# A change to a kernel

A Trainium2 kernel in Tile. Each change is traced through the code before it is run; then its result is given, and at the end why.

## The inputs

From the reference program:

~~~python
D_MODEL = 1024
BATCH = 1
SEQ = 1024
DEPTH = 1
DEC_BATCH = 1
DEC_SEQ = 512
PAST_LEN = 128
M_HEADS = 4
M_HEAD_DIM = 256
M_WIDTH = M_HEADS * M_HEAD_DIM
M_CHUNK = 128
M_CONV = 3
A_PATTERNS = ((128, 1), (512, 4), (2048, 16))
N_GROUPS = 3
A_HEADS = 8
A_HEAD_DIM = 64
A_WIDTH = A_HEADS * A_HEAD_DIM
A_QBLOCK = 64
N_BUCKETS = 32
MAX_DISTANCE = 1024
EPS = 1e-6
N_BRANCHES = 2
IN_SPLITS = (2 * M_WIDTH, M_WIDTH, M_WIDTH, M_WIDTH, 2 * M_HEADS, 2 * M_HEADS,
             3 * N_GROUPS * A_WIDTH, A_WIDTH, N_BRANCHES * D_MODEL)
IN_COLS = sum(IN_SPLITS)
kernel_name = "hybrid_mlstm_dilated_attn_encoder"
_drawn_inputs = setup_inputs
def setup_inputs(seed: int = 0) -> dict:
    key = jax.random.key(seed)
    ks = jax.random.split(key, 14)
    f32 = jnp.float32
    nrm = lambda k_, shape: jax.random.normal(k_, shape, f32)
    return {
        "x_prompt": nrm(ks[0], (BATCH, SEQ, D_MODEL)),
        "x_sample": nrm(ks[1], (DEC_BATCH, DEC_SEQ, D_MODEL)),
        "pre_norm_w": 1.0 + 0.1 * nrm(ks[2], (DEPTH, D_MODEL)),
        "w_in": nrm(ks[3], (DEPTH, D_MODEL, IN_COLS)) * D_MODEL ** -0.5,
        "m_conv_w": nrm(ks[4], (DEPTH, M_CONV, 2 * M_WIDTH)) * M_CONV ** -0.5,
        "m_conv_b": 0.01 * nrm(ks[5], (DEPTH, 2 * M_WIDTH)),
        "m_igate_b": 0.1 * nrm(ks[6], (DEPTH, 2, M_HEADS)),
        "m_fgate_b": jnp.linspace(3.0, 6.0, M_HEADS, dtype=f32)[None, None, :] + 0.1 * nrm(ks[7], (DEPTH, 2, M_HEADS)),
        "m_head_norm_w": 1.0 + 0.1 * nrm(ks[8], (DEPTH, M_HEADS, M_HEAD_DIM)),
        "w_proj_m": nrm(ks[9], (DEPTH, M_WIDTH, D_MODEL)) * M_WIDTH ** -0.5,
        "w_proj_a": nrm(ks[10], (DEPTH, A_WIDTH, D_MODEL)) * A_WIDTH ** -0.5,
        "w_out": nrm(ks[11], (DEPTH, D_MODEL, D_MODEL)) * D_MODEL ** -0.5,
        "post_norm_w": 1.0 + 0.1 * nrm(ks[12], (DEPTH, D_MODEL)),
        "rel_bias_table": 0.5 * nrm(ks[13], (N_BUCKETS, N_GROUPS, A_HEADS)),
    }
def setup_inputs(seed=0):
    import zlib
    import numpy as np
    out = dict(_drawn_inputs(seed))
    spreads = {}
    factors = {'m_conv_b': 8.0, 'm_igate_b': 42.989}
    for name, (base, spread) in spreads.items():
        noise = np.random.default_rng([zlib.crc32(name.encode()), seed]).standard_normal(out[name].shape)
        drawn = base * np.exp(spread * noise) if base else spread * noise
        out[name] = __import__('jax').numpy.asarray(drawn.astype(out[name].dtype))
    for name, factor in factors.items():
        out[name] = (out[name] * factor).astype(out[name].dtype)
    return out
~~~

## The kernel

This version passes the check below. Parts that the changes do not touch are left out, as marked.

~~~python
import itertools
import math
from contextlib import ExitStack
import numpy as np
import concourse.bass as bass
import concourse.tile as tile
from concourse import mybir
from concourse.masks import make_identity
import concourse._compat as _compat
def _quiet(msg, *args, **kwargs):
    kwargs.pop("level", None)
_compat.warn_once_per_call_stack = _quiet
# ... lines 13 to 20 left out
P = 128
D = 1024
KT = D // P
BLK = 512
# ... lines 25 to 35 left out
VW = 322
# ... lines 37 to 39 left out
B11, T2, B21, T3, T1, T4, B22 = range(7)
# ... lines 41 to 54 left out
class Tokens:
    def __init__(self, dram, S, x, y, name):
        self.S, self.x, self.y, self.n, self.nblk, self.name = S, x, y, S // P, S // BLK, name
        t = lambda shape, what, dt=F32: dram.tile(shape, dt, name=f"{what}_{name}")
        self.qk = t([16, P, S], "qk")
        self.vs = t([2, S, D], "vs")
        self.G = t([8, P, S], "G")
        self.aqk = t([2, 24, P, S], "aqk")
        self.av = t([S, 1536], "av")
        self.az = t([4, P, S], "az")
        self.gt = t([2, 8, P, S], "gt")
        self.rw = t([8, S] if S == BLK else [8, self.n, 2, P], "rw")
        self.ym = t([12, P, S], "ym")
        self.og = t([3, 4, S, OW], "og")
class Rot:
    def __init__(self, net, bufs):
        self.net, self.at = net, 0
        self.bufs = [{F32R: b, F32: b.bitcast(F32)} for b in bufs]
        for i, b in enumerate(self.bufs):
            for x in b.values():
                net.owner[id(x)] = (self, i)
    def __call__(self, dt=F32):
        i = self.at % len(self.bufs)
        self.at += 1
        self.net.flush(lambda p: p[3] == (self, i))
        return self.bufs[i][dt]
class Unit:
    def __init__(self, srcs, make):
        self.srcs, self.make = srcs, make
class Fill:
    def __init__(self, net, units):
        self.net, self.units, self.gen = net, list(units), None
        self.srcs = [x for u in self.units for x in u.srcs]
        self.raws, self.ready, self.taken, self.base, self.ahead = [], [], 0, 0, 2
        self.rate = self.due = 0.0
        self.done = 0
    def load(self):
        more = 2
        while (len(self.ready) < min(self.base + len(self.net.wsplit), self.taken + self.ahead, len(self.srcs))
               and (more or len(self.ready) < self.taken)):
            more -= 1
            self.fetch(len(self.ready) + 1)
            self.ready.append(self.net.split_w(*self.raws[len(self.ready)]))
            self.fetch(len(self.ready) + 1)
    def fetch(self, n):
        while len(self.raws) < min(n, len(self.srcs)):
            self.raws.append(self.net.load_w(*self.srcs[len(self.raws)]))
    def weights(self, first=True):
        if first:
# ... lines 104 to 110 left out
    def stage(self, steps, shares):
        self.rate, self.due = steps / shares, float(self.done)
    def step(self):
        while self.gen is not None or self.units:
            if self.gen is None:
                self.gen = self.units.pop(0).make(self.weights)
            if next(self.gen, self) is not self:
                self.done += 1
# ... lines 119 to 121 left out
    def __call__(self, share):
        self.due += share * self.rate
        while self.done < round(self.due) and self.step():
            pass
    def until(self, done):
        assert self.done <= done
        while self.done < done:
            self.step()
class Net:
    def __init__(self, tc, a):
        self.tc, self.nc, self.a = tc, tc.nc, a
        self.clock = self.lag = 0
        self.pending, self.owner = [], {}
        self.defer, self.mixed, self.rows = False, set(), {}
        self.queued, self.pace = [], 1
# ... lines 137 to 148 stand in the diff
        else:
            (queue or self.nc.sync).dma_start(out, src)
    def flush(self, which):
        now = [p for p in self.pending if which(p)]
        self.pending = [p for p in self.pending if not which(p)]
        for _, _, x, _ in now:
            self.nc.sync.dma_start(*x)
    def tick(self):
        self.clock += 1
        for _ in range(min(self.pace, len(self.queued))):
            self.fetch(*self.queued.pop(0)[1])
        self.flush(lambda p: p[0] <= self.clock)
    def queue(self, group, *load):
        self.queued.append((group, load))
    def spread(self, rounds):
        self.pace = -(-len(self.queued) // rounds)
    def need(self, group):
        while any(g == group for g, _ in self.queued):
            self.fetch(*self.queued.pop(0)[1])
# ... lines 168 to 173 left out
    def load_w(self, src, kt=KT, cols=P):
        raw = self.wraw.pop(0)
        self.wraw.append(raw)
        self.nc.sync.dma_start(raw[:, :kt * cols], src)
        return raw, kt * cols
    def split_w(self, raw, n):
        nc = self.nc
        hi, lo = self.wsplit.pop(0)
        self.wsplit.append((hi, lo))
        self.splits = (nc.scalar.activation(hi[:, :n], raw[:, :n], AF.Copy),
                       nc.vector.tensor_sub(lo[:, :n], raw[:, :n], hi[:, :n].bitcast(F32)))
        return hi[:, :n], lo[:, :n]
    def root(self, xt, r, junk):
        nc = self.nc
        nc.scalar.activation(junk, xt, AF.Square, accum_out=r[:, 0:1])
        nc.gpsimd.tensor_scalar(r[:, 1:2], r[:, 0:1], 1.0 / D, EPS, op0=OP.mult, op1=OP.add)
        nc.gpsimd.tensor_tensor(r[:, 2:3], r[:, 1:2], self.mhalf, op=OP.pow)
        return r[:, 2:3]
    def norm(self, xt, r, junk, pw=None):
        r = self.root(xt, r, junk)
        if pw is None:
            return self.nc.vector.tensor_scalar(xt, xt, r, None, op0=OP.mult)
        return self.nc.vector.scalar_tensor_tensor(xt, xt, r, pw, op0=OP.mult, op1=OP.mult)
    def turn_in(self, parts, ps, out, k, w=None):
# ... lines 198 to 202 left out
        if w is None:
            end = nc.scalar.activation(hi, p, AF.Copy)
            nc.vector.tensor_sub(lo, p, hi.bitcast(F32))
        else:
            end = nc.scalar.activation(hi, p, AF.Copy, scale=w)
# ... lines 208 to 224 left out
    def bias_tables(self, sb, ps, dram):
# ... lines 226 to 231 left out
        for i, (g, _) in enumerate(CASES):
# ... lines 233 to 248 left out
    def combos(self, ps, H, xt, r, junk, pw, minus, again, diag):
# ... lines 250 to 253 left out
        terms = {B21: [(b0, plus)], B22: [(b1, plus)], T3: [(b1, plus), (a1, neg)],
                 T1: [(a0, plus)], T2: [(b1, plus)], T4: [(b0, plus), (b1, neg)]}
        def lead():
            ps_ = [ps.tile([P, BLK], F32, name="d") for _ in range(4)]
            for t in range(4):
                nc.vector.tensor_scalar(diag[t], self.ident, self.root(xt[0][t], r[t], junk), None, op0=OP.mult)
                for k in range(4):
                    nc.tensor.matmul(ps_[k][:, t * P:(t + 1) * P], a0[t][:, k * P:(k + 1) * P], diag[t], start=t == 0,
                                     stop=True, skip_group_check=True)
            for k in range(4):
                hi, lo, w = H[0][B11][:, k], H[1][B11][:, k], self.prew[:, k:k + 1]
                nc.scalar.activation(hi, ps_[k], AF.Copy, scale=w)
# ... lines 266 to 270 left out
        def sub(m):
            for t in range(4):
                if m == T1:
# ... lines 274 to 276 left out
        def put(m, k):
            if m == T4 and k == 0:
                again()
            p = ps.tile([P, BLK], F32, name="d")
            for t in range(4):
                for i, (x, one) in enumerate(terms[m]):
                    of, to = x[t][:, k * P:(k + 1) * P], p[:, t * P:(t + 1) * P]
                    if i == 0 and m not in (B21, B22):
                        nc.tensor.transpose(to, of, one)
                    else:
                        nc.tensor.matmul(to, of, one, start=t == i == 0, stop=True, skip_group_check=True)
            hi, lo = H[0][m][:, k], H[1][m][:, k]
            nc.scalar.activation(hi, p, AF.Copy)
            if m not in (B21, B22):
                self.low = nc.vector.tensor_sub(lo, p, hi.bitcast(F32))
                return None
            def rest():
                nc.tensor.matmul(p, minus, hi, start=False, stop=True, skip_group_check=True)
                nc.scalar.activation(lo, p, AF.Copy)
            return rest
        return lead, norm, sub, put
    def sums(self, wa, wb, s):
        nc = self.nc
        nc.vector.tensor_add(s[:, 0], wb[:, 0], wb[:, 1])
        nc.vector.tensor_sub(wb[:, 0], wa[:, 0], wb[:, 0])
        nc.vector.tensor_sub(s[:, 1], s[:, 0], wa[:, 0])
    def value_weights(self, sb):
        return [sb.tile([P, 2, 4 * VW], F32, name=x, bufs=1) for x in ("va", "vb", "vsum")]
    def value_group(self, g, T, H, sb, us, co, ps, late=None, begin=None, u3=None, more=None, turn=None):
        nc = self.nc
        store = nc.sync.dma_start
        N = 4 * VW
        place = lambda: [sb.tile([P, N], F32R, name=x, bufs=2) for x in ("vhi", "vlo")]
        if g:
            first, wa, wb, s = place(), *self.value_weights(sb)
            for kh in range(2):
                nc.sync.dma_start(wa[:, kh], self.a["w_vp"][g, 0, kh])
            for kh in range(2):
                nc.sync.dma_start(wb[:, kh], self.a["w_vp"][g, 1, kh])
        else:
            first, wa, wb, s, (lead, norm, sub, put) = begin
        def split(x, at=None, parts=1):
            hi, lo = at or place()
            with self.tc.high_priority():
                for i in range(parts):
                    c = slice(i * N // parts, (i + 1) * N // parts)
                    ends = (nc.scalar.activation(hi[:, c], x[:, c], AF.Copy),
# ... lines 324 to 331 stand in the diff
            for i in range(4):
                for j in range(4):
# ... lines 334 to 340 stand in the diff
            r = slice(blk * BLK + t * P, blk * BLK + (t + 1) * P)
            c0 = 2 * VW * g + VW * jc
            lo, hi = c0, c0 + VW
            if lo < 16:
                nc.scalar.activation(self.gates_of(T, blk * 4 + t), c[:, 0:16].rearrange("p (j h) -> p j h", h=4), AF.Copy)
            a0, a1 = max(lo, 16), min(hi, 16 + D)
            if a0 < a1:
                w = a1 - a0
                z = vz()
                x = c[:, a0 - c0:a1 - c0]
                nc.scalar.activation(z[:, 0, :w], x, AF.Copy)
                nc.vector.tensor_sub(z[:, 1, :w], x, z[:, 0, :w].bitcast(F32))
                store(T.vs[:, r, a0 - 16:a1 - 16].rearrange("a t c -> t a c"), z[:, :, :w].bitcast(F32))
            a0 = max(lo, 16 + D)
            if a0 < hi:
                store(T.av[r, a0 - 16 - D:hi - 16 - D], c[:, a0 - c0:])
        vz = lambda: (more.tile([P, 2, VW], F32R, name="vzm", bufs=2) if more and next(turn) > 2 else
                      co.tile([P, 2, VW], F32R, name="vz", bufs=3))
        tile_ = lambda name, bufs: (us if name[:2] == "u2" else co).tile([P, VW], F32, name=name, bufs=bufs)
        u2 = [tile_(("u2", "u2b")[g % 2], 4) for _ in range(4)]
        add = nc.vector.tensor_add
        if g == 0:
            lead()
            w11, low = split(wa[:, 0], first, 2), []
            def with_m1():
# ... lines 366 to 374 left out
                low.append(last.ins)
                rest = [put(B21, 0)]
                yield
                for k in range(1, 4):
                    rest.append(put(B21, k))
                    rest.pop(0)()
                rest.pop(0)()
                yield
            def with_m2():
                rest = [put(B22, 0), put(B22, 1)]
                yield
                rest += [put(B22, 2), put(B22, 3)]
                rest.pop(0)(), rest.pop(0)()
                yield
                put(T3, 0)
                rest.pop(0)(), rest.pop(0)()
                put(T3, 1)
                yield
                put(T3, 2), put(T3, 3)
                low.append(self.low.ins)
                yield
            def with_m7():
                put(T1, 0), put(T1, 1)
                yield
                put(T1, 2), put(T1, 3)
                with self.tc.issue_after(low[1]):
                    sub(T2)
                yield
                put(T2, 0), put(T2, 1)
                yield
                put(T2, 2), put(T2, 3)
                low.append(self.low.ins)
                yield
            def with_m6():
                for k in range(4):
                    put(T4, k)
                    yield
            m1 = product(B11, w11, with_m1(), True)
            for t in range(4):
                nc.scalar.activation(u2[t], m1[t][:, :VW], AF.Copy)
            w12 = split(wa[:, 1])
            with self.tc.issue_after(low[0]):
                self.sums(wa, wb, s)
            m2 = product(B21, w12, with_m2())
            held = []
            for t in range(4):
                held.append(tile_("u2b", 4))
                add(held[t], u2[t], m2[t][:, :VW])
            with self.tc.issue_after(low[0]):
                sub(T1)
            m7 = product(T3, split(wb[:, 0]), with_m7())
            for t in range(4):
                add(u3[t], u2[t], m7[t][:, :VW])
            with self.tc.issue_after(low[1]):
                s2 = split(s[:, 1])
            m6 = product(T2, s2, with_m6())
            with self.tc.issue_after(low[2]):
                nc.vector.tensor_sub(s[:, 1], wa[:, 1], s[:, 1])
            for t in range(4):
                add(u2[t], u2[t], m6[t][:, :VW])
# ... lines 435 to 493 stand in the diff
        with self.tc.high_priority():
            self.nc.scalar.activation(hi[:, :n], x, AF.Copy)
            self.split_end = self.nc.vector.tensor_sub(lo[:, :n], x, hi[:, :n].bitcast(F32))
        return [(hi[:, i].rearrange("p (k c) -> p k c", c=P), lo[:, i].rearrange("p (k c) -> p k c", c=P))
# ... lines 498 to 504 stand in the diff
            with self.tc.high_priority():
                last = self.nc.sync.dma_start(w, self.a["w_in"][u].rearrange("p (a c) -> p a c", a=2))
            ws.append(w)
        at = [sb.tile([P, 2, 2, BLK], F32R, name="phla", bufs=2) for _ in range(2)]
        a1 = self.pair_split(ws[0], at[0])
        s = sb.tile([P, 2, BLK], F32, name="psum_w", bufs=2)
        self.nc.gpsimd.tensor_add(s[:, 0], ws[1][:, 0], ws[1][:, 1])
        self.nc.gpsimd.tensor_sub(s[:, 1], s[:, 0], ws[0][:, 0])
        s12 = self.pair_split(s, at[1])
        self.nc.gpsimd.tensor_sub(ws[1][:, 0], ws[0][:, 0], ws[1][:, 0])
# ... lines 515 to 547 stand in the diff
        cw = self.cw[:, u]
        nc.gpsimd.memset(raw[:, 0:1], 0.0)
        nc.gpsimd.memset(raw[:, S + 1:S + 2], 0.0)
        y, th = w(), w()
        nc.scalar.activation(y, raw[:, 0:S], AF.Identity, scale=cw[:, 0:1], bias=cw[:, 3:4])
        for i in (1, 2):
            nc.vector.scalar_tensor_tensor(y, raw[:, i:i + S], cw[:, i:i + 1], y, op0=OP.mult, op1=OP.add)
        nc.scalar.activation(th, y, AF.Tanh, scale=1.0 if u < U_MK else 16.0)
        nc.vector.scalar_tensor_tensor(y, th, 1.0, y, op0=OP.add, op1=OP.mult)
        self.put(("qk", T.S, u), T.qk[u], y, y)
    def silu(self, c, g, w):
        nc = self.nc
        th = w()
        nc.scalar.activation(th, c, AF.Tanh, scale=0.5)
        if g is None:
            g = th
            nc.vector.scalar_tensor_tensor(g, th, 1.0, c, op0=OP.add, op1=OP.mult)
        else:
            nc.vector.scalar_tensor_tensor(g, th, 1.0, g, op0=OP.add, op1=OP.mult)
        return g
    def gated(self, T, i, g):
        nc = self.nc
        nc.scalar.activation(g, g, AF.Copy, scale=self.hnw[:, i:i + 1])
        self.put(("G", T.S, i), T.G[i], g, g, nc.scalar)
    def att_unit(self, j, c, T, w):
# ... lines 573 to 581 left out
        for h, l, x in parts:
            nc.scalar.activation(h, x, AF.Copy, scale=1.0 if keys else 0.125)
# ... lines 584 to 586 left out
    def short_input(self, ps, xt):
        nc = self.nc
        self.hT = [[self.take(f"H{2 * q + i}").rearrange("p (k t) -> p k t", k=4) for i in range(2)] for q in range(2)]
# ... lines 590 to 595 left out
    def unit(self, u, use):
        def make(weights):
            w = weights()
            ps = self.ps_d.tile([P, BLK], F32, name="dense")
            for k in range(KT):
                c = slice(k * P, (k + 1) * P)
                h = self.hT[k // 4]
                self.mm3(ps, (w[0][:, c], w[1][:, c]), (h[0][:, k % 4], h[1][:, k % 4]), k == 0, k == KT - 1)
# ... lines 604 to 607 left out
    def value_unit(self, u, T):
# ... lines 609 to 611 left out
        def make(weights):
            w = [[x.rearrange("p (k c) -> p k c", c=W) for x in weights(kh == 0)] for kh in range(2)]
            for t in range(T.n):
                ps = self.ps_d.tile([P, BLK], F32, name="dense")
                ts = slice(t * P, (t + 1) * P)
                for k in range(KT):
                    wh, wl = w[k // 4]
                    hi, lo = self.hT[k // 4]
                    self.mm3(ps[:, :W], (hi[:, k % 4, ts], lo[:, k % 4, ts]), (wh[:, k % 4], wl[:, k % 4]), k == 0,
# ... lines 621 to 625 left out
        def put(t, ts, ps):
            if u == 0:
                nc.scalar.activation(self.gates_of(T, t), ps[:, 256:VG].rearrange("p (j h) -> p j h", h=4), AF.Copy)
            if u < 4:
                of = self.sw(F32R)
                z = of.rearrange("p (a c) -> p a c", a=2)
                nc.scalar.activation(z[:, 0], ps[:, :256], AF.Copy)
                nc.vector.tensor_sub(z[:, 1], ps[:, :256], z[:, 0].bitcast(F32))
                self.put(("vs", T.S, u), T.vs[:, ts, 256 * u:256 * u + 256].rearrange("a t c -> t a c"), z.bitcast(F32), of)
            else:
                z = self.sw()
                nc.scalar.activation(z[:, :256], ps[:, :256], AF.Copy)
                self.put(("av", T.S, u - 4), T.av[ts, 256 * (u - 4):256 * (u - 3)], z[:, :256], z)
        return Unit(srcs, make)
    def short_units(self, T):
# ... lines 641 to 643 left out
        def conv(u):
            def use(p):
                self.sg()
                nc.scalar.activation(self.sraw[:, 1:1 + BLK], p, AF.Copy)
# ... lines 648 to 653 left out
        def o_unit(i):
            def use(p):
                self.gated(T, i, self.silu(p, kept.pop(i), w))
# ... lines 657 to 690 left out
    def lanes(self, T, sb, bank):
# ... lines 692 to 703 left out
        nc.vector.tensor_scalar(u1, e, 1.0, None, op0=OP.add)
# ... lines 705 to 714 left out
        nc.vector.tensor_tensor_scan(bc, one, lf, 0.0, op0=OP.mult, op1=OP.add)
        u = li
        nc.vector.tensor_sub(u, li, bc)
        nc.vector.tensor_tensor_scan(cm, zero, u, NEG, op0=OP.add, op1=OP.max)
# ... lines 719 to 735 left out
        nc.vector.tensor_tensor_scan(flat(ma), flat(row[:, 0]), flat(row[:, 1]), 0.0, op0=OP.add, op1=OP.max)
# ... lines 737 to 770 left out
    def ml_load(self, T, h):
# ... lines 772 to 782 left out
        for i, x in enumerate([both[0][:, :1032], both[0][:, 1032:]] if S == BLK else both):
# ... lines 784 to 789 left out
            v.append(x)
        return {"q": q, "k": k, "v": v, "C": [None, None]}
    def mlstm(self, T, fill, steps, first, banks, lead, after, beside=()):
# ... lines 793 to 795 left out
        head, made, turns, rws = {0: first}, {}, {}, {}
        beside = iter(beside)
        self.lag = 2 if n > 4 else 3
        with ExitStack() as stack:
# ... lines 800 to 803 left out
            spare = {b: bank[b]() for b in banks}
            psum = lambda b: spare.pop(b, None) if b in spare else bank[b]()
# ... lines 806 to 813 left out
            def prepare(h):
# ... lines 815 to 817 left out
                for c0 in range(0, n, 4):
# ... lines 819 to 823 left out
                    nc.scalar.activation(st[h % 2][:, c0:c0 + 4], p, AF.Copy)
                    yield
                    for c in (c0, c0 + 2):
# ... lines 827 to 831 left out
                        nc.scalar.activation(kT[:, :, cs], p.rearrange("p (a x) d -> p a (x d)", a=2), AF.Copy)
# ... lines 833 to 840 left out
            def front(k):
# ... lines 842 to 856 left out
                nc.scalar.activation(sch, rm, AF.Copy)
                nc.gpsimd.tensor_sub(scl, rm, sch.bitcast(F32))
                m = made[k] = {"rw": rw, "sc": (sch, scl), "fl": flc}
                if i > 0:
# ... lines 861 to 864 left out
                    nc.scalar.activation(qh, qw, AF.Copy)
                    nc.gpsimd.tensor_sub(ql, qw, qh.bitcast(F32))
                    m["q"] = (qh, ql)
                if i < n - 1:
# ... lines 869 to 871 left out
                    nc.scalar.activation(kh, kc, AF.Copy, scale=wsc)
                    nc.vector.scalar_tensor_tensor(kl, kc, wsc, kh.bitcast(F32), op0=OP.mult, op1=OP.subtract)
                    m["k"] = (kh, kl)
            def core(k):
                h, i, d = rounds[k]
                x, m = head[h], made.pop(k)
# ... lines 878 to 883 left out
                C = x["C"]
# ... lines 885 to 893 left out
                if i > 0:
                    qh, ql = m["q"]
                    _, ch, cl = C[d]
# ... lines 897 to 1023 left out
    def mlstm_short(self, T, fill, steps, first, banks, lead, after, beside=()):
# ... lines 1025 to 1027 left out
        head, made, turns, ms, sums = {0: first}, {}, {}, {}, {}
        beside = iter(beside)
        self.lag = 3
        with ExitStack() as stack:
# ... lines 1032 to 1080 left out
            def core(k, d):
# ... lines 1082 to 1089 left out
                if d == 0:
                    sums[k] = sb.tile([P, 8], F32, name="r", bufs=3), sb.tile([P, 256], F32, name="hs")
# ... lines 1092 to 1221 left out
        tiles, later = [], self.later
# ... lines 1223 to 1293 left out
    def attend(self, T, fill, steps, first, banks, outs, after=None, beside=None, at=()):
        nc = self.nc
        self.lag = 3
        with ExitStack() as st:
# ... lines 1298 to 1301 left out
            spare = {b: make(b) for b in banks}
            self.bank = lambda b: spare.pop(b) if b in spare else make(b)
# ... lines 1304 to 1307 left out
            self.xo_end = fill.done + steps
            def ready(u):
# ... lines 1310 to 1314 left out
                return self.attention(T, u, first if u == 0 else self.att_load(T, u), bias, sb, ps)
# ... lines 1316 to 1318 left out
            for i in range(12):
                now = coming
                for j, t in enumerate(now):
# ... lines 1322 to 1331 left out
                    if j == 1:
                        self.need(("table", i))
                        self.later.pop(i, lambda: None)()
                    tiles.append(t)
# ... lines 1336 to 1338 left out
            for _ in range(3):
                self.tick()
                tiles.append(None)
# ... lines 1342 to 1345 left out
    def att_round(self, tiles, fill):
        for age, stage in ((0, 0), (1, 1), (2, 2), (None, None), (3, 3)):
            if age is None:
                fill(1)
            elif age < len(tiles) and tiles[-1 - age] is not None:
                tiles[-1 - age][stage]()
    def combine(self, T, bank, cs, ys, sb, azs, slow):
# ... lines 1353 to 1359 left out
        by = lambda x: x.rearrange("p g (a b) -> p g a b", a=4)
# ... lines 1361 to 1384 left out
        def add(t):
            y = ys[t % 2][:, :1536].rearrange("p (g x) -> p g x", g=3)
            nc.vector.tensor_add(y[:, 0], y[:, 0], y[:, 1])
            nc.vector.tensor_add(y[:, 0], y[:, 0], y[:, 2])
# ... lines 1389 to 1398 left out
        for t in range(T.n):
# ... lines 1400 to 1403 left out
            for step in (lambda: w.append(weigh(t)), lambda: mix(t, w[t]), lambda: add(t)):
# ... lines 1405 to 1418 left out
        self.mixed.add(T)
# ... lines 1420 to 1422 left out
    def split(self, T, b, row, places, halves):
        nc = self.nc
        while row == 8 and T not in self.mixed:
            yield
        halves += [[self.place(which, i), self.place(which, i + j)] for which, i, j in places]
        got = []
        for j, (hi, lo) in enumerate(halves):
            for k in range(5):
                if k < 4:
                    r = row + 4 * j + k
                    t = self.rows_in.pop(0)
                    self.rows_in.append(t)
                    got.append(t)
                    self.fetch(("ym", T.S, min(r // 2, 4)), t, T.ym[r, :, b * BLK:(b + 1) * BLK])
                if k:
                    t = got.pop(0)
                    nc.scalar.activation(hi[:, k - 1], t, AF.Copy)
                    nc.gpsimd.tensor_sub(lo[:, k - 1], t, hi[:, k - 1].bitcast(F32))
                yield
    def along(self, units, make, every):
        got = {}
        def wrap(u, last):
            def go(weights):
                if "g" not in got:
                    got["g"], got["n"] = make(), 0
                for _ in u.make(weights):
# ... lines 1449 to 1452 left out
                if last:
                    for i, _ in enumerate(got["g"]):
                        assert i < 99
            return Unit(u.srcs, go)
        return [wrap(u, u is units[-1]) for u in units]
    def branches(self, T, b, odd, before):
        nc, a = self.nc, self.a
        yb, ya, m2 = self.rows[T, b], [], []
# ... lines 1461 to 1465 left out
        def proj_m(weights):
            m2[:] = [self.place(1 - odd, i, F32) for i in (0, 2)]
            gate(1, 0)
            for ct in range(KT):
                wm = weights()
                pm = self.ps_d.tile([P, BLK], F32, name="dense")
                for k in range(KT):
                    c = slice(k * P, (k + 1) * P)
                    hi, lo = yb[k // 4]
                    self.mm3(pm, (wm[0][:, c], wm[1][:, c]), (hi[:, k % 4], lo[:, k % 4]), k == 0, k == KT - 1)
                    if k == 3:
                        gate(*((1, ct + 1) if ct < KT - 1 else (0, 0)))
                    if k == KT - 1:
                        nc.vector.scalar_tensor_tensor(m2[ct // 4][:, ct % 4], gates.pop((1, ct)), 1.0, pm, op0=OP.add, op1=OP.mult)
                    yield
        def proj_a(weights):
            for ct in range(KT):
                if ct % 2 == 0:
                    wa = weights()
# ... lines 1485 to 1487 left out
                for k in range(4):
                    c = slice((ct % 2 * 4 + k) * P, (ct % 2 * 4 + k + 1) * P)
                    self.mm3(pa, (wa[0][:, c], wa[1][:, c]), (yh[:, k], yl[:, k]), k == 0, k == 3)
                    if k == 1:
                        gate(0, ct + 1)
                    if k == 3:
                        mg = self.osb.tile([P, BLK], F32, name="mg", bufs=2)
                        nc.vector.scalar_tensor_tensor(mg, gates.pop((0, ct)), 1.0, pa, op0=OP.add, op1=OP.mult)
                        nc.vector.tensor_add(mg, mg, m2[ct // 4][:, ct % 4])
                        nc.scalar.activation(mh[:, ct % 4], mg, AF.Copy)
                        nc.gpsimd.tensor_sub(ml[:, ct % 4], mg, mh[:, ct % 4].bitcast(F32))
                    yield
        return (self.along(before, lambda: self.split(T, b, 0, [(odd, 0, 1), (odd, 2, 1)], yb), 3)
                + self.along([Unit([(a["w_pm"][ct],) for ct in range(KT)], proj_m)],
                             lambda: self.split(T, b, 8, [(1 - odd, 1, 2)], ya), 4)
                + [Unit([(a["w_pa"][ct],) for ct in range(KT // 2)], proj_a)])
    def xo_next(self, fill):
        for i, (which, bufs) in enumerate(self.xo_bufs):
            if which != "stage" or fill.done + 14 < self.xo_end:
                break
        x = self.xo_bufs.pop(i)
        self.xo_bufs.append(x)
        self.flush(lambda p: p[3] == ("xo", x[0]))
        return x
    def final(self, T, b):
        nc, a = self.nc, self.a
        m = self.rows[T, b] = []
        def make(weights):
            sb = self.osb
            fill = weights.__self__
            self.flush(lambda p: p[3] is not None and p[3][0] is self.sw)
# ... lines 1519 to 1522 left out
            def close(u, t, c, p):
# ... lines 1524 to 1531 left out
                nc.gpsimd.tensor_scalar(ss[:, t, 5:6], ss[:, t, 4:5], 1.0 / D, 4 * EPS, op0=OP.mult, op1=OP.add)
                nc.gpsimd.tensor_tensor(ss[:, t, 6:7], ss[:, t, 5:6], self.mhalf, op=OP.pow)
                nc.vector.tensor_mul(o1, p, pw[:, c])
                for hf, x in enumerate((o[t], o1)):
                    c2 = slice(hf * BLK, (hf + 1) * BLK)
                    nc.vector.scalar_tensor_tensor(xt[hf], x, ss[:, t, 6:7], xt[hf], op0=OP.mult, op1=OP.add)
                    self.pending.append((self.clock + 2, "y", (T.y[r0:r0 + P, c2], xt[hf]), ("xo", which)))
# ... lines 1539 to 1541 left out
            for slot in range(2 * 8 + 2):
                for i in (slot // 2 - 1, slot // 2):
# ... lines 1544 to 1547 left out
                    if t == 0:
                        w[u, kp] = [x.rearrange("p (k c) -> p k c", c=BLK) for x in weights(u == kp == 0)]
# ... lines 1550 to 1553 left out
                    for k in (2 * kp, 2 * kp + 1):
                        hi, lo = m[k // 4]
                        self.mm3(p[i], (hi[:, k % 4, ts], lo[:, k % 4, ts]), (wk[0][:, k % 2], wk[1][:, k % 2]),
# ... lines 1557 to 1561 left out
                        if k == KT - 1:
                            close(u, t, c, p.pop(i))
# ... lines 1564 to 1569 left out
def body(tc, a):
# ... lines 1571 to 1573 left out
    with ExitStack() as st:
# ... lines 1575 to 1577 left out
        N.dram = dram = st.enter_context(tc.tile_pool(name="dram", bufs=1, space=DRAM))
# ... lines 1579 to 1583 left out
        ps = N.pool(sps, "ps", 8, "left", PSUM)
        with ExitStack() as s1:
            hp = N.pool(s1, "H", 1, "left")
            place = lambda x, m: hp.tile([P, 4, BLK], F32R, name=f"H{x}{m}")
            H = [[place(x, m) for m in range(7)] for x in "hl"]
            s2, late = ExitStack(), []
            with ExitStack() as sv:
                vw = N.pool(sv, "vw", 1, "left")
                us = N.pool(s2, "us", 1, "right")
                s3, s4 = ExitStack(), ExitStack()
                begin = [vw.tile([P, 4 * VW], F32R, name=x, bufs=2) for x in ("vhi", "vlo")], *N.value_weights(vw)
                r = [us.tile([P, 4], F32, name=f"xr{t}") for t in range(8)]
                one = us.tile([P, VW], F32, name="u2", bufs=4)[0:1, :P]
                diag = [us.tile([P, VW], F32, name="u2b", bufs=4)[:, :P] for _ in range(4)]
                xp = N.pool(s3, "x0", 1, "left"), N.pool(s4, "x1", 1, "right")
                xt = [[xp[i].tile([P, D], F32, name=f"x{i}{t}") for t in range(4)] for i in range(2)]
                minus = H[1][T4][:, 3, :P]
                spare = H[0][T4].bitcast(F32).rearrange("p a c -> p (a c)")
                row, pw = spare[0:1, D:], spare[:, :D]
                rows = lambda i, t: nc.sync.dma_start(xt[i][t], A.x[i * BLK + t * P:i * BLK + (t + 1) * P])
                weights = lambda j, kh: nc.sync.dma_start(begin[1 + j][:, kh], a["w_vp"][0, j, kh])
# ... lines 1605 to 1608 left out
                weights(0, 0)
                for t in range(4):
                    rows(1, t)
                for j, kh in ((0, 1), (1, 0), (1, 1)):
                    weights(j, kh)
# ... lines 1614 to 1618 left out
                nc.scalar.activation(minus, N.ident, AF.Copy, scale=-1.0)
                opened = []
                def co():
                    if not opened:
                        s4.close()
                        opened.append(N.pool(s2, "co", 1, "right"))
                    return opened[0]
                def again():
                    H[0][T4] = place("h", T4)
                turns = N.combos(ps, H, xt, r, H[1][T4][:, :2].rearrange("p a c -> p (a c)"), pw, minus, again, diag)
                values = [N.value_group(0, A, H, vw, us, co, ps, None, (*begin, turns), [x[:, :VW] for x in xt[0]])]
                next(values[0])
                N.small(N.const)
                N.gate_tile(A, N.const)
                for _ in values[0]:
                    pass
                s3.close()
                more, turn = N.pool(sv, "more", 1, "left"), itertools.cycle(range(5))
                values += [N.value_group(g, A, H, vw, us, co, ps, late if g == 3 else None, more=more, turn=turn)
                           for g in range(1, 4)]
                next(values[1])
                with ExitStack() as s4:
                    lanes = N.lanes(A, N.pool(s4, "lane", 1, "right"), lambda: ps.tile([P, BLK], F32, name="d"))
                    for g in range(1, 3):
                        for j, _ in enumerate(values[g]):
                            if j % 3 == 0:
                                with tc.issue_after(N.splits[0].ins), tc.issue_after(N.splits[1].ins):
                                    next(lanes, None)
                    for _ in lanes:
                        pass
                    N.bias_tables(N.pool(s4, "tab", 1, "right"), ps, dram)
                for _ in range(7):
                    next(values[3])
            with ExitStack() as s4:
                sb = N.pool(s4, "pairs", 1, "left")
                coming = N.pair_weights(U_AQ, U_AQ + 1, sb)
                with tc.issue_after(N.split_end.ins):
                    for _ in values[3]:
                        pass
                for x in late:
                    with tc.issue_after(coming[1].ins):
                        nc.sync.dma_start(*x)
                s2.close()
                with ExitStack() as s3:
                    cp = N.pool(s3, "c", 3, "right")
                    wk = N.pool(s3, "work", 4, "right")
                    w = lambda dt=F32: wk.tile([P, 2 * BLK], F32R, name="pwk").bitcast(dt)
                    rows = 0
                    for kind, i in ([("att", j) for j in range(0, 24, 2)] + [("conv", u) for u in range(0, 16, 2)]
# ... lines 1668 to 1670 left out
                        weights, q = coming or N.pair_weights(ua, ub, sb)
                        coming = None
                        c = N.unit_pair(weights, H, sb, cp, ps)
# ... lines 1674 to 1697 left out
                for j in range(8):
                    u = (U_GA if j < 4 else U_GB) + j % 4 * 2
                    c = N.unit_pair(N.pair_weights(u, u + 1, sb)[0], H, sb, cp, ps)
                    if j < 7:
                        gates(j, c)
                    if j < 4:
                        xt.append(xs.tile([P, D], F32, name=f"xs{j}"))
                        nc.sync.dma_start(xt[j], B.x[j * P:(j + 1) * P])
                        N.norm(xt[j], xs.tile([P, 4], F32, name=f"xr{j}"), junk)
        with ExitStack() as s1:
            s1.enter_context(tc.manual_schedule(engines={mybir.EngineType.PE, mybir.EngineType.SP}))
            N.defer = True
            ring = N.pool(s1, "ring", 1, "left")
            N.wraw = [ring.tile([P, RING], F32, name=f"wraw{i}") for i in range(2)]
            N.wsplit = [[ring.tile([P, RING], F32R, name=f"w{x}{i}") for x in "hl"] for i in range(3)]
            N.arena = N.pool(s1, "arena", 1, "left")
            N.gate_tile(B, N.pool(s1, "gates", 1, "left"))
# ... lines 1715 to 1724 left out
            with ExitStack() as s2, tc.issue_after(N.splits[0].ins), tc.issue_after(N.splits[1].ins):
                end = N.short_input(N.pool(s2, "turn", 6, "right", PSUM), xt)
# ... lines 1727 to 1732 left out
            def hold(name, make):
                def go():
                    kept[name] = make()
                return go
            with ExitStack() as s2:
                sp = N.pool(s1, "sp", 1, "right")
# ... lines 1739 to 1741 left out
                N.mlstm(A, fill, STEPS[0], N.ml_load(A, 0), ("a", "num", "kv"), 4,
                        hold("qkv", lambda: N.att_load(A, 0)))
                with ExitStack() as s3:
                    lanes = N.lanes_short(B, N.pool(s3, "lane2", 1, "right"), lambda: N.bank("o").rearrange("p a b -> p (a b)"))
                    N.attend(A, fill, STEPS[1], kept["qkv"], ("pt", "o", "lg"), 10, hold("head", lambda: N.ml_load(B, 0)),
                             lanes, range(44, 96, 10))
                    for _ in lanes:
                        pass
                    N.flush(lambda p: True)
                with ExitStack() as s3:
                    small = N.pool(s3, "mix", 1, "right")
                    azs = [small.tile([P, BLK], F32, name=f"az{i}") for i in range(2)]
                    beside = N.combine(A, lambda: N.ml_ps.tile([P, 4, P], F32, name="a"), ("V0b", "V1b"), ("K0", "K1"), small, azs, True)
                    N.mlstm_short(B, fill, STEPS[2], kept["head"], ("num", "a"), 1,
                            hold("qkv", lambda: N.att_load(B, 0)), beside)
                    for _ in beside:
# ... lines 1758 to 1763 left out
            N.osb = N.pool(s1, "out", 1, "left")
# ... lines 1765 to 1769 left out
            end = N.pool(s1, "end", 1, "right")
            N.xo_bufs.insert(0, ("late", [end.tile([P, BLK], F32, name=f"xo2{i}") for i in range(2)]))
            with ExitStack() as s2:
                cmb_ps = N.pool(s2, "cmb_ps", 2, "right", PSUM)
# ... lines 1774 to 1779 left out
                for _ in mixed:
# ... lines 1781 to 1783 left out
            while fill.step():
                if fill.done % 8 == 0:
                    N.tick()
            N.flush(lambda p: True)
def _layout(i):
# ... lines 1789 to 1803 left out
    out = {
        "w_v": values(w[:, v_cols]),
        "w_vp": by_group.reshape(2, 4, P, 4, 2, VW).transpose(3, 4, 0, 2, 1, 5).reshape(4, 2, 2, P, 4 * VW),
# ... lines 1807 to 1831 left out
~~~

## The check

Each version is built for the chip and then run in the instruction-level simulator with its race detector on. The run must end, and the outputs must be finite and agree with the reference within bounds. A version can fail by a data race, a semaphore race, a deadlock, NaN or inf, wrong values, a read of memory that it has not written, or a refusal by the build. The simulator fills memory that was never written with NaN and refuses most reads of bytes that still belong to an earlier tile. Tile gives a tile its slot at its first write; tiles of one tag take their slots in the order in which the code first writes them, while other ready work may be reordered; a deadlock over slots is found when the kernel is built.

## Change 1, to the kernel above

~~~diff
--- before.py
+++ after.py
@@ -137,12 +137,12 @@
     def pool(self, stack, name, bufs, side, space=None):
         kw = {} if space is None else {"space": space}
         return stack.enter_context(self.tc.tile_pool(name=name, bufs=bufs, side=side, reuse_waits="tile", **kw))
-    def mm3(self, out, lhs, rhs, start, stop):
+    def mm3(self, out, lhs, rhs, start, stop, more=False):
         nc = self.nc
         (lh, ll), (rh, rl) = lhs, rhs
-        nc.tensor.matmul(out, lh, rh, start=start, stop=False)
-        nc.tensor.matmul(out, lh, rl, start=False, stop=False)
-        nc.tensor.matmul(out, ll, rh, start=False, stop=stop)
+        nc.tensor.matmul(out, lh, rh, start=start, stop=False, skip_group_check=more)
+        nc.tensor.matmul(out, lh, rl, start=False, stop=False, skip_group_check=more)
+        nc.tensor.matmul(out, ll, rh, start=False, stop=stop, skip_group_check=more)
     def put(self, key, out, src, of, queue=None):
         if self.defer:
             self.pending.append((self.clock + self.lag, key, (out, src), self.owner.get(id(of))))
@@ -324,8 +324,8 @@
                             nc.vector.tensor_sub(lo[:, c], x[:, c], hi[:, c].bitcast(F32)))
             self.splits = ends
             return hi.rearrange("p (k c) -> p k c", c=VW), lo.rearrange("p (k c) -> p k c", c=VW)
-        def product(m, w, turns=(), outer=False):
-            banks = [ps.tile([P, BLK], F32, name="d") for _ in range(4)]
+        def product(m, w, turns=(), outer=False, onto=None):
+            banks = [ps.tile([P, BLK], F32, name="d") for _ in range(4)] if onto is None else onto
             turns = iter(turns)
             if outer:
                 next(turns)
@@ -334,7 +334,7 @@
                     t, k = (j, i) if outer else (i, j)
                     ts = slice(t * P, (t + 1) * P)
                     self.mm3(banks[t][:, :VW], (H[0][m][:, k, ts], H[1][m][:, k, ts]), (w[0][:, k], w[1][:, k]),
-                             k == 0, k == 3)
+                             onto is None and k == 0, k == 3, True)
                 next(turns, None)
             return banks
         def out(t, blk, jc, c):
@@ -435,59 +435,71 @@
                 add(u3[t], u3[t], m6[t][:, :VW])
             yield
             co = co()
-        else:
-            self.sums(wa, wb, s)
-            m1 = product(B11, split(wa[:, 0], first))
-            for t in range(4):
-                nc.scalar.activation(u2[t], m1[t][:, :VW], AF.Copy)
-            w12 = split(wa[:, 1])
-            s2 = split(s[:, 1])
-            nc.vector.tensor_sub(s[:, 1], wa[:, 1], s[:, 1])
-            yield
-            m2 = product(B21, w12)
-            co = co()
-            for t in range(4):
-                c = tile_("co", 3)
-                add(c, u2[t], m2[t][:, :VW])
-                out(t, 0, 0, c)
-            yield
-            m6 = product(T2, s2)
-            for t in range(4):
-                add(u2[t], u2[t], m6[t][:, :VW])
-            yield
-            m7 = product(T3, split(wb[:, 0]))
-            u3 = []
-            for t in range(4):
-                u3.append(tile_("u3", 4))
-                add(u3[t], u2[t], m7[t][:, :VW])
-            yield
-        if g == 0:
             with self.tc.issue_after(low[2]):
                 s1 = split(s[:, 0])
-        else:
-            s1 = split(s[:, 0])
-        m5 = product(T1, s1)
-        if g == 0:
+            m5 = product(T1, s1)
             for t, c in enumerate(held):
                 out(t, 0, 0, c)
+            for t in range(4):
+                add(u2[t], u2[t], m5[t][:, :VW])
+                c = tile_("co", 3)
+                add(c, u3[t], m5[t][:, :VW])
+                out(t, 1, 1, c)
+            yield
+            m4 = product(T4, split(wb[:, 1]))
+            for t in range(4):
+                add(u3[t], u3[t], m4[t][:, :VW])
+                out(t, 0, 1, u3[t])
+            yield
+            m3 = product(B22, split(s[:, 1]))
+            yield
+            for t in range(4):
+                add(u2[t], u2[t], m3[t][:, :VW])
+                out(t, 1, 0, u2[t])
+            return
+        self.sums(wa, wb, s)
+        copy = lambda to, of: nc.scalar.activation(to, of[:, :VW], AF.Copy)
+        sum_ = product(B11, split(wa[:, 0], first))
+        for t in range(4):
+            copy(u2[t], sum_[t])
+        w12 = split(wa[:, 1])
+        s2 = split(s[:, 1])
+        nc.vector.tensor_sub(s[:, 1], wa[:, 1], s[:, 1])
+        yield
+        m2 = product(B21, w12)
+        co = co()
+        for t in range(4):
+            c = tile_("co", 3)
+            add(c, u2[t], m2[t][:, :VW])
+            out(t, 0, 0, c)
+        yield
+        product(T2, s2, onto=sum_)
+        for t in range(4):
+            copy(u2[t], sum_[t])
+        yield
+        m5 = product(T1, split(s[:, 0]))
+        e5 = [tile_("u3", 4) for _ in range(4)]
+        for t in range(4):
+            copy(e5[t], m5[t])
+        yield
+        if late is not None:
+            store = lambda *x: late.append(x)
+        product(T3, split(wb[:, 0]), onto=sum_)
+        for t in range(4):
+            add(e5[t], e5[t], sum_[t][:, :VW])
+            out(t, 1, 1, e5[t])
+        yield
+        product(B22, split(s[:, 1]), onto=m5)
         for t in range(4):
             add(u2[t], u2[t], m5[t][:, :VW])
+            out(t, 1, 0, u2[t])
+        yield
+        product(T4, split(wb[:, 1]), onto=sum_)
+        yield
+        for t in range(4):
             c = tile_("co", 3)
-            add(c, u3[t], m5[t][:, :VW])
-            out(t, 1, 1, c)
-        yield
-        if late is not None:
-            store = lambda *x: late.append(x)
-        m4 = product(T4, split(wb[:, 1]))
-        for t in range(4):
-            add(u3[t], u3[t], m4[t][:, :VW])
-            out(t, 0, 1, u3[t])
-        yield
-        m3 = product(B22, split(s[:, 1]))
-        yield
-        for t in range(4):
-            add(u2[t], u2[t], m3[t][:, :VW])
-            out(t, 1, 0, u2[t])
+            copy(c, sum_[t])
+            out(t, 0, 1, c)
     def pair_split(self, x, hl):
         n = x.shape[1]
         hi, lo = hl[:, 0], hl[:, 1]
@@ -498,7 +510,7 @@
                 for i in range(n)]
     def pair_weights(self, ua, ub, sb):
         ws = []
-        us = [sb.tile([P, BLK], F32, name=f"pu{i}", bufs=4 - i) for i in (2, 3)]
+        us = [sb.tile([P, BLK], F32, name=f"pu{i}", bufs=1) for i in range(3)]
         bs = [sb.tile([P, 2, 2, BLK], F32R, name="phlb", bufs=2) for _ in range(2)]
         for u in (ua, ub):
             w = sb.tile([P, 2, BLK], F32, name="pw_raw", bufs=4)
@@ -515,33 +527,32 @@
         return (*ws, a1, s12, s, bs, us), last
     def unit_pair(self, weights, H, sb, cp, ps):
         nc = self.nc
-        wa, wb, (a11, a12), (s1, s2), s, places, (u2, u3) = weights
+        wa, wb, (a11, a12), (s1, s2), s, places, (e1, e6, e5) = weights
         split = self.pair_split
-        def product(m, w):
-            p = ps.tile([P, BLK], F32, name="d")
+        def product(m, w, onto=None):
+            p = ps.tile([P, BLK], F32, name="d") if onto is None else onto
             for k in range(4):
-                self.mm3(p, (w[0][:, k], w[1][:, k]), (H[0][m][:, k], H[1][m][:, k]), k == 0, k == 3)
+                self.mm3(p, (w[0][:, k], w[1][:, k]), (H[0][m][:, k], H[1][m][:, k]), onto is None and k == 0, k == 3, True)
             return p
         nc.gpsimd.tensor_sub(s[:, 1], wa[:, 1], s[:, 1])
         s3, a22 = split(wb, places[0])
         c = [cp.tile([P, 2 + 2 * BLK], F32, name="c") for _ in range(2)]
         q = [[c[j][:, 1 + b * BLK:1 + (b + 1) * BLK] for b in range(2)] for j in range(2)]
-        m1 = product(B11, a11)
-        nc.scalar.activation(u2, m1, AF.Copy)
-        m6 = product(T2, s2)
+        sum_ = product(B11, a11)
+        nc.scalar.activation(e1, sum_, AF.Copy)
         m2 = product(B21, a12)
-        nc.vector.tensor_add(q[0][0], u2, m2)
-        nc.vector.tensor_add(u2, u2, m6)
-        m7 = product(T3, s3)
-        nc.vector.tensor_add(u3, u2, m7)
+        nc.vector.tensor_add(q[0][0], e1, m2)
+        product(T2, s2, sum_)
+        nc.scalar.activation(e6, sum_, AF.Copy)
         m5 = product(T1, s1)
-        nc.vector.tensor_add(q[1][1], u3, m5)
-        nc.vector.tensor_add(u2, u2, m5)
-        m4 = product(T4, a22)
-        nc.vector.tensor_add(q[1][0], u3, m4)
+        nc.scalar.activation(e5, m5, AF.Copy)
+        product(T3, s3, sum_)
+        nc.vector.tensor_add(q[1][1], e5, sum_)
         s4, = split(s[:, 1:2], places[1])
-        m3 = product(B22, s4)
-        nc.vector.tensor_add(q[0][1], u2, m3)
+        product(B22, s4, m5)
+        nc.vector.tensor_add(q[0][1], e6, m5)
+        product(T4, a22, sum_)
+        nc.scalar.activation(q[1][0], sum_, AF.Copy)
         return c
     def conv_unit(self, u, T, raw, w):
         nc, S = self.nc, T.S
~~~

### Trace

1. The hunks, in order.
 - `mm3` gains `more`, passed as `skip_group_check` to its three matmuls.
 - The value `product` gains `onto`: no new `"d"` tiles, no `start`, and `more=True`.
 - `value_group`: for g==0 the shared tail moves inside the branch and ends in `return`. For g≥1 the order becomes B11, B21, T2 onto `sum_`, T1, T3 onto `sum_`, B22 onto `m5`, T4 onto `sum_`. Tags `u2`/`u2b`, `u3` (now `e5`) and `co` are touched, and `late` starts at another place.
 - `pair_weights`: tags `pu2` (2 slots) and `pu3` (1) become `pu0..pu2` with 1 each.
 - `unit_pair`: the same reordering with one bank per product.

2. `mm3`. Other callers leave `more=False`, so they only state the flag as false. `put` in the unchanged code already passes `skip_group_check=True` and, in `rest`, continues with `start=False` after a matmul that had `stop=True`. The keyword and the pattern are therefore accepted.

3. Accumulation bits. With `onto=None`, each bank's first matmul has `start` at k=0 over columns 0..321 (values) or 0..511 (pairs). The Trainium skill's PSUM page says a matmul without the first flag adds where the bit is set, and that engine reads or writes do not change the bits. Does anything clear bits between B11 and T2? Each of the four banks is its own `"d"` tile, and no other group lives in it. With `onto`, `onto is None and k == 0` is False for every k, so all twelve matmuls of a bank add. The copy between the groups only reads, and the page allows a synchronised read of a partial sum. Write-after-read against that copy is ordered by the tile's tracked accesses. Closed.

4. Algebra, against the old branch. Old: (0,0)=M1+M2; u2=M1+M6; u3=u2+M7; (1,1)=u3+M5; (0,1)=u3+M4; (1,0)=M1+M6+M5+M3.
 New values: `u2`=M1, (0,0)=`u2`+M2. After T2, `sum_`=M1+M6 is copied into `u2`. `e5`=M5. After T3, `sum_`=M1+M6+M7 and `e5+sum_` goes to (1,1). After B22, `m5`=M5+M3 and `u2+m5` goes to (1,0). After T4, `sum_`=M1+M6+M7+M4 goes to (0,1). All four agree.
 Pairs: q[0][0]=e1+m2, q[1][1]=e5+sum_, q[0][1]=e6+m5, q[1][0]=sum_ after T4. These match the old assignments.

5. Weights for each product. `s2 = split(s[:, 1])` is traced before `s[:, 1]` is overwritten by `wa[:, 1] - s[:, 1]`, and B22 splits that new value. T1 takes `s[:, 0]`, T3 `wb[:, 0]`, T4 `wb[:, 1]`, the same pairings as before. In pairs, `s4` is split from the updated `s[:,1:2]` into `places[1]`, and a22 still sits in `places[0]`. Two `vhi`/`vlo` slots still serve one split after another; the third split waits on the B11 matmuls, which do not wait on it.

6. The `u2` overwrite. `copy(u2[t], sum_[t])` after T2 replaces M1. The only reader of M1, `add(c, u2[t], m2[t][:, :VW])`, is traced earlier, so the tracked write-after-read orders it. In pairs no overwrite occurs, because e1, e6 and e5 are separate.

7. PSUM slots, 8 for tag `d`. In group 1: `sum_` takes 4, `m2` takes 4, `m5` needs 4. Can `m5` be served? `m2` is released after the four adds into `c`, whose three `co` slots turn over through `out`. Slots come from a free pool, so `m5` takes those four while `sum_` keeps its own. Strict rotation is not what Tile does.
 Eight are then held from T1 to B22. Group 1 has had its B11 yield consumed by `next(values[1])`, so j=0 is after B21 and j=3 is after T3, where `next(lanes)` may ask for a `d` bank with all 8 held. That bank's first write waits, but B22 goes onto `m5` and takes no new slot, so it is ready work that may be scheduled first if PE's order is not fixed; the `add` then frees `m5`.
 Group 2 has j=3 after T1 and closes the same way. The `issue_after` edges there go from lanes' instructions to the splits, not back. Whether lanes keeps a bank across a yield lies in left-out lines; nothing printed shows it.

8. Yield counts. New branch: after B11, B21, T2, T1, T3, B22, T4, which is seven. `for _ in range(7): next(values[3])` therefore stops before the last copies, and the loop under `issue_after(N.split_end.ins)` runs the tail. `split_end` is a DVE instruction and the tail has only ACT copies with deferred stores, so no edge is added. This alters timing only.

9. `late` in g=3. `store` becomes the appender before T3, so `e5` (4 slots), `u2b` (4 slots) and then four `c` tiles of tag `co` (3 slots) await deferred DMAs. Does the fourth `c` deadlock? Its copy waits for one of c0..c2 to be released, which needs that tile's late store.
 The late stores are traced later on SP, behind `coming[1]`. That last weight DMA needs only `pairs` space from the old left pools; those readers are splits and products up to T4, none of which needs c3. So the store of c0 issues, c3's slot frees, the copy runs, and the last store follows.
 Meanwhile `sum_[3]` holds one bank, and seven are enough for a pair's three. The later `c` and `work` pools over `us`/`co` space wait for these stores, which do not wait on them. Closed.
 In g=3, c0=1932 and 2254 exceed 1040, so `out` makes no `z` tile and only appends the `T.av` store.

10. `co` binding and tiles. `co = co()` runs after B21 and before `e5`, `c` and `vz` are allocated; `u2` comes from `us` earlier. For g==0 `co = co()` still precedes the `held` outs, `low[2]` is filled by T2's `put`s, and the moved lines keep their order. `late` is None for g=0, so dropping it there changes nothing.

11. `pu` slots. Old 2+1 tiles, new 1+1+1, of 2 KiB each: equal space. With one slot, the next pair's e1 copy waits for this pair's `tensor_add` into q[0][0]. PSUM use is three live banks per pair with up to eight available, so waiting pairs do not block the current one. The `coming` pair calls `tile()` early, but slots go by first write, in pair order.

12. Operands. Each DVE add has one PSUM input (`sum_`, `m5` or `m2`) and one SBUF input. ACT copies go from PSUM to fp32 SBUF, at element-aligned offsets in `c`. Shapes are [P, 322] against `[:, :VW]`, or [P, 512] against a whole bank. Each of e1, e6 and e5 is written before its read.

13. Weighing. Values agree, bits persist, and no printed cycle over slots appears. The riskiest places are the `d` bank wanted by lanes while `sum_` and `m5` hold all eight, closed by `product(B22, split(s[:, 1]), onto=m5)` needing no slot, and the fourth late `c`, closed by the SP store of c0 being independent of it. The remaining doubt is a slot deadlock through unprinted lanes code. The forecast is a pass.

Verdict before the run: it passes the check (chance of passing: 80 in 100).

### Result

The version deadlocked.

~~~text
DeadlockException: Deadlock detected!
Tile va_2041 (needed by I-2044, InstDMACopy from kernel.py::313) is waiting for a slot of tag 'va' (without tag= or offset=, a tile's tag is its name) of pool 'vw' (bufs=1); all of that tag's slots are held by va_1540.
Tile d_1370 (needed by I-1371, InstMatmult from kernel.py::735) is waiting for a slot of tag 'd' (without tag= or offset=, a tile's tag is its name) of pool 'ps' (bufs=8); all of that tag's slots are held by d_1004, d_1005, d_1006, d_1007, d_1234, d_1235, d_1236, d_1237.
Tile vhi_1538 (needed by I-1554, InstActivation from kernel.py::323) is waiting for a slot of tag 'vhi' (without tag= or offset=, a tile's tag is its name) of pool 'vw' (bufs=2); all of that tag's slots are held by vhi_1386, vhi_1458.
Tile vb_2042 (needed by I-2046, InstDMACopy from kernel.py::315) is waiting for a slot of tag 'vb' (without tag= or offset=, a tile's tag is its name) of pool 'vw' (bufs=1); all of that tag's slots are held by vb_1541.
If the tiles on a line above must be live at the same time, raise bufs= for their tag or give some of them another tag.
  line 1839, in kernel: with tile.TileContext(nc, schedule_with_timeline_sim=True) as tc:
~~~

## Trying a fix

Step 7 of the trace found the place and closed it wrongly. d_1370 is the bank lanes asks for at j=3 of group 1, after T3; d_1004 to d_1007 are sum_, d_1234 to d_1237 m5. vhi_1386 and vhi_1458, the B22 and T4 splits, stay held, so B22 never overtook I-1371; vhi_1538, va_2041 and vb_2042 queue behind.

~~~diff
--- before.py
+++ after.py
@@ -1653,5 +1653,5 @@
                     for g in range(1, 3):
                         for j, _ in enumerate(values[g]):
-                            if j % 3 == 0:
+                            if j % 3 == g:
                                 with tc.issue_after(N.splits[0].ins), tc.issue_after(N.splits[1].ins):
                                     next(lanes, None)
~~~

With j % 3 == g, lanes is called after T2 and after B22 in both groups: j = 1, 4 in group 1 and j = 2, 5 in group 2. There sum_ holds four banks and the traced adds free the other four, so no overtaking is needed. One fewer call falls inside the loops; the drain loop takes the rest. Risks are a bank that unprinted lanes code keeps across a yield, and the fourth late c with three co slots, which this deadlock may have hidden. Chance of passing: 77 in 100.

The patched version passed the check.

The run confirms that the build now completes with the lanes steps at `j % 3 == g`; the patched version was not run on a chip. It bears out the bank count but does not isolate why B22 stayed behind I-1371, which was inferred. The patch cures the fault and keeps the whole change. It gives up one lanes call inside the value loops. Group 2's old j=3 is also mended, untested alone.

## Why change 1 failed

The rule that decides the case comes from the trace order and the message: where a first write needs a slot that only later-traced work can free, the build completes only if the scheduler issues that work first. The scheduler may let ready work overtake a waiting instruction, but not on an engine whose order `manual_schedule` fixes, as it fixes PE's here.

Before the change, each product of groups 1 to 3 except `m3` was evacuated before its yield, and `m3` held four of eight banks across one. Four were therefore always free where lanes asked.

On a chip. The build stops while the instructions are being ordered, so no program exists and nothing reaches a chip.

The trace in hindsight. Step 7 found the exact place, "where `next(lanes)` may ask for a `d` bank with all 8 held", and then dismissed it: "B22 goes onto `m5` and takes no new slot, so it is ready work that may be scheduled first". That took PE's order as not fixed; here `manual_schedule` fixes it, so B22 could not go first.

The printed code showed the danger. The lanes step is traced before B22, only the splits carry `high_priority`, and all eight releases come from adds and copies that wait on matmuls traced after it.

"Group 2 has j=3 after T1 and closes the same way" places j=3 correctly, but its closure rests on the same step. Whether that place alone would stop the build was not run; the patched version moves it too.

Step 13 carried the closure into the forecast. The bank counts, yield counts and algebra recount correctly. Step 9's fourth `c` also remains in the patched version, which builds.

To carry over. When a change keeps PSUM banks live across a generator's yields, count the held slots at each yield where another generator allocates from that tag. If all are held and only later-traced matmuls free them, check for a `manual_schedule` on PE: under it the scheduler cannot run those first.
